# A change to a kernel

A Trainium2 kernel in raw Bass. Each change is traced through the code before it is run; then its result is given, and at the end why.

## The inputs

From the reference program:

~~~python
D_MODEL = 1024
BATCH = 1
SEQ = 512
DEPTH = 2
GRID_W = 64
CTX_LEN = 256
N_MIXERS = 2
D_FF = 4 * D_MODEL
N_MOD = 6
NORM_EPS = 1e-6
MLA_HEADS = 8
MLA_NOPE = 128
MLA_ROPE = 64
MLA_V = 128
MLA_Q_RANK = 384
MLA_KV_RANK = 256
ROPE_BASE = 10000.0
Q_BLOCK = 128
GLA_HEADS = 4
GLA_DK = D_MODEL // 2 // GLA_HEADS
GLA_DV = D_MODEL // GLA_HEADS
GLA_GATE_RANK = 16
GLA_TAU = 16.0
GLA_CHUNK = 64
N_MIXERS_2 = 4
DN_ALPHA = (2.0 * DEPTH) ** 0.25
DN_BETA = (8.0 * DEPTH) ** -0.25
LN_EPS = 1e-5
GDN_HEADS = 8
GDN_DK = D_MODEL // GDN_HEADS
GDN_DV = D_MODEL // GDN_HEADS
GDN_CONV = 4
GDN_CHUNK = 64
RET_HEADS = 4
RET_DK = D_MODEL // RET_HEADS
RET_DV = 2 * D_MODEL // RET_HEADS
RET_CHUNK = 128
RET_ROPE_BASE = 10000.0
GMLP_CHUNK = 128
GMLP_WIDTH = 2 * D_MODEL
GMLP_GROUPS = 8
SB_HEADS = 16
SB_DH = D_MODEL // SB_HEADS
SB_BLOCK = 128
FFN_HIDDEN = ((8 * D_MODEL // 3 + 255) // 256) * 256
FFN_CONV = 3
F32 = jnp.float32
_drawn_inputs = setup_inputs
def setup_inputs(seed=0):
    out = dict(first_inputs(seed))
    for name, value in second_inputs(seed + 1).items():
        if name != "x":
            out[name + "_2"] = value
    return out
def setup_inputs(seed=0):
    import zlib
    import numpy as np
    out = dict(_drawn_inputs(seed))
    spreads = {}
    factors = {'mla_g_q': 8.0,
     'mla_g_kv': 5.35,
     'gla_b_gate': 3.069,
     'gla_g_o': 51.139,
     'cond_b_2': 34.928,
     'ada_b_2': 4.539,
     'ffn_conv_b_2': 8.0,
     'gdn_norm_w_2': 21.352}
    for name, (base, spread) in spreads.items():
        noise = np.random.default_rng([zlib.crc32(name.encode()), seed]).standard_normal(out[name].shape)
        drawn = base * np.exp(spread * noise) if base else spread * noise
        out[name] = jnp.asarray(drawn.astype(out[name].dtype))
    for name, factor in factors.items():
        out[name] = (out[name] * factor).astype(out[name].dtype)
    return out
~~~

## The kernel

This version passes the check below. Parts that the changes do not touch are left out, as marked.

~~~python
import numpy as np
import concourse.bass as bass
from concourse import mybir
from contextlib import ExitStack
ACT = mybir.ActivationFunctionType
ALU = mybir.AluOpType
F32 = mybir.dt.float32
F32R = mybir.dt.float32r
U32 = mybir.dt.uint32
XY = mybir.AxisListType.XY
P = 128
D = 1024
DB = D // P
CTX, SEQ = 256, 512
T = CTX + SEQ
# ... lines 16 to 20 left out
MLA_H, NOPE, ROPE, Q_RANK, KV_RANK = 8, 128, 64, 384, 256
# ... lines 22 to 91 left out
for _k, (_s, _n) in enumerate([
    ("h0", 8), ("cq", 3), ("ckv", 2), ("y0", 8), ("h0m", 8), ("y0m", 8),
# ... lines 94 to 99 left out
class Steps:
    def __init__(self, eng, sem):
        self.eng, self.sem, self.n, self.it, self.per, self.local = eng, sem, 0, None, 0, 0
    def did(self, ins):
        ins.then_inc(self.sem, 1)
        if self.it is None:
# ... lines 106 to 108 left out
    def settle(self, but=0):
        v = self.n - but if self.it is None else self.it * self.per + (self.n + self.local - but)
        self.eng.wait_ge(self.sem, v)
# ... lines 112 to 116 left out
def first_and_second_block(nc, A, out):
    ctx = ExitStack()
    with ctx:
# ... lines 120 to 129 left out
        xT = sb("xT", [P, DB, T])
# ... lines 131 to 137 left out
        ln_col = sb("ln_col", [P, 3, 2, DB])
        eps = sb("eps", [P, 2])
        sq = sb("sq", [P, 2, T])
        rstd = sb("rstd", [P, T])
# ... lines 142 to 149 left out
        with ExitStack() as plain:
            def first(name, shape, dt=F32):
                return plain.enter_context(nc.sbuf_tensor(name, shape, dt))
            hT = first("hT", [P, DB, T])
            arena = first("arena", [P, FFB * T])
            wring = [first(f"wring{s}", [P, 4096]) for s in range(2)]
        with ExitStack() as plain:
            first("hT_", [P, DB, T])
            first("before_x_hi", [P, 2 * DB * T])
            x_hi_seq = first("x_hi_seq", [P, DB, SEQ], F32R)
# ... lines 160 to 285 left out
        r_v = hT[:, :, 0:CTX].rearrange("p (t a) n -> p t a n", a=2)
        r_gate = xT[:, :, 0:CTX].rearrange("p (e a) n -> p e a n", a=2)
        mod_acc = tab.rearrange("p (s v n) -> p s v n", s=2, v=2)
        mod_w = [rows_or_mod[:, 0, :], rows_or_mod[:, 1, :], rstd[:, 0:MOD_N], mod_acc[:, 1, 1, :]]
        mod_psum = sc[:, 1, 1, :]
        first_w = [rows_or_mod[:, 0, :], rows_or_mod[:, 1, :], tab[:, 1408:1408 + MOD_N], first_slot]
        cond_acc = rstd[:, 0:256]
# ... lines 293 to 308 left out
        x_high, x_split = sem("x_high"), sem("x_split")
# ... lines 310 to 312 left out
        ln_cols = sem("ln_cols")
# ... lines 314 to 316 left out
        dve_step, act_step = sem("dve_step"), sem("act_step")
# ... lines 318 to 330 left out
        n_mul, h_ready = sem("n_mul"), sem("h_ready")
# ... lines 332 to 373 left out
        def half_cols(stage, j):
            return HALF_COLS.get((stage, j), HALF_COLS[stage])
        def parts(s, k, n):
            return [w[s][:, 0:k * n].rearrange("p (k n) -> p k n", k=k) for w in (w_hi, w_lo)]
        def in_two(a):
            return a.rearrange("p (a n) -> p a n", a=2)
        def x_hole(k):
            return x_hi_holes[:, :, k * T:k * T + CTX]
        def x_parts(n, k):
            if n == T:
                return [(h, HALF, x_hi[:, k, t], x_lo[:, k, t]) for h, t in ((0, slice(0, HALF)), (1, slice(HALF, T)))]
            return [(0, n, x_hi_seq[:, k, :], x_lo[:, k, CTX:T])]
        def seq_parts(k):
            return [(0, SEQ, x_hi[:, k, CTX:T], x_lo[:, k, CTX:T])]
        def hole_parts(k):
            return [(0, SEQ, x_hole(k), x_lo[:, k, CTX:T])]
        def out_parts(stage, k):
            if stage == "mla_out":
                return [(h, HALF, x_lo[:, k, t], attn_lo[:, k, t]) for h, t in ((0, slice(0, HALF)), (1, slice(HALF, T)))]
            if stage == "ret_out":
                hi = x_lo[:, k, CTX:T] if k < DB else x_hi_seq[:, k - DB, :]
# ... lines 395 to 409 left out
        def ln_square(b):
            return sums[:, 2, :] if b % 2 == 0 else rstd[:, 0:SEQ]
# ... lines 412 to 554 left out
        def _(pool):
# ... lines 556 to 573 left out
            for phase, ready in enumerate((16, 32, 40)):
# ... lines 575 to 578 left out
                pool.wait_ge(n_mul, ready)
# ... lines 580 to 587 left out
        def _(pe):
# ... lines 589 to 599 left out
            def block_ready(k, after):
                if after is not None:
                    pe.wait_ge(h_ready, after + k + 1)
# ... lines 603 to 644 left out
            def end_sums(name, stage, i):
                emptied(pe, stage, *divmod(DB - 1, UNITS[stage]))
                pe.matmul(sc[:, 0, 1, :], ones, xT[:, DB - 1, CTX:T], start=False, stop=True).then_inc(n_mean, 1)
                pe.wait_ge(n_sq, NORMS[name][1] + DB)
                pe.matmul(sc[:, 0, 0, :], ones, ln_square(DB - 1), start=False, stop=True).then_inc(n_used, 1)
            seq_h = lambda k: hT[:, k, CTX:T]
            all_h = lambda k: hT[:, k, :]
# ... lines 652 to 680 left out
            for h in range(2):
                last = pe.matmul(sc[:, 0, h, 0:HALF], ones, rstd[:, h * HALF:(h + 1) * HALF], start=True, stop=True)
# ... lines 683 to 807 left out
            def split_product(u, w, m, k, x, start, stop, rows=P):
                for h, n, hi, lo in x:
                    for i, (a, b) in enumerate(((0, hi), (0, lo), (1, hi))):
                        o = u[0:rows, h, 0:n] if len(b.shape) == 2 else in_two(u[:, h, 0:n])
# ... lines 812 to 1212 left out
            with pe.Fori(0, RET_H) as it:
# ... lines 1214 to 1226 left out
                for g in range(2):
                    w = split_group(S, it, 2 + g, DB, 256)
                    for t in range(LT):
# ... lines 1230 to 1234 left out
                        for k in range(DB):
                            if t == 0 and k == DB // 2:
                                second_half(S, it, 2 + g)
                            hi, lo = x_hi_seq[:, k, tok], x_lo[:, k, CTX + t * P:CTX + (t + 1) * P]
# ... lines 1239 to 1267 left out
                    last = pe.matmul(unit(S, 10)[:, 0, :], ones, r_o[:, b, :], start=b == 0, stop=b == 3)
                last.then_inc(acc_ready, 1)
                claim(pe, S, it, 11)
                for b in range(4):
                    pe.wait_ge(r_sq, it * 4 + b + 1)
                    last = pe.matmul(unit(S, 11)[:, 0, :], ones, r_sqr[:, b, :], start=b == 0, stop=b == 3)
                last.then_inc(acc_ready, 1)
            out_proj("ret_out", 2 * DB, 1, norm=("ln1", 2))
            ffn(1)
            pe.wait_ge(x_ready, 64)
            for t in range(LT):
                if t >= 2:
                    pe.wait_ge(o_moved, t - 1)
                for b in range(DB):
                    last = pe.transpose(flat(sc[:, t % 2])[:, b * P:(b + 1) * P],
                                        xT[:, b, CTX + t * P:CTX + (t + 1) * P], ident)
                last.then_inc(o_turned, 1)
        @block.scalar
        def _(act):
            st = Steps(act, act_step)
            f = act.activation
            LN_EXP, SILU, SIGMOID = "natural_log_exp_and_others", "silu_and_others", "sigmoid_and_others"
            def functions(name):
                act.preload_act_table_set(name)
            def squares(name, src, n, ready=None):
                _, b0, nb = NORMS[name]
                for b in range(nb):
                    if ready is not None:
                        ready(b)
                    if name in ADDED:
                        act.wait_ge(n_used, b0 + (b if b != 1 else 0))
                    elif b0 + b >= 2:
                        act.wait_ge(n_used, b0 + b - 1)
                    f(squared(name, b)[:, 0:n], src(b), ACT.Square).then_inc(n_sq, 1)
            def deviation(name, n, width, e=0):
                k, b0, nb = NORMS[name]
                act.wait_ge(n_used, b0 + nb)
                i, o = (sc[:, 0, :, 0:HALF], halves(rstd)) if n == T else (sc[:, 0, 0, 0:n], rstd[:, 0:n])
                st.did(f(o, i, ACT.Ln, scale=1.0 / width, bias=eps[:, e:e + 1]))
                st.settle()
                f(o, o, ACT.Exp, scale=-0.5).then_inc(n_std, 1)
            def high_input(n, b, h0, holes=False):
                act.wait_ge(h_ready, h0 + b + 1)
                if holes:
                    f(x_hole(b), in_two(hT[:, b, CTX:T]), ACT.Copy).then_inc(x_high, 1)
                else:
                    f(x_hi[:, b, :] if n == T else x_hi_seq[:, b, :], hT[:, b, T - n:T], ACT.Copy).then_inc(x_high, 1)
            def affine(l, q, n, mul0, split=False):
                for b in range(DB):
                    act.wait_ge(n_mul, mul0 + b + 1)
                    if n == T:
                        f(hT[:, b, 0:CTX], hT[:, b, 0:CTX], ACT.Identity, scale=dcol[:, l, q, b, 1:2],
                          bias=mod[:, l, 24 * (q // 2) + b, 1:2])
                    f(hT[:, b, CTX:T], hT[:, b, CTX:T], ACT.Identity, scale=dcol[:, l, q, b, 0:1],
                      bias=mod[:, l, 24 * (q // 2) + b, 0:1]).then_inc(h_ready, 1)
                    if split:
                        high_input(n, b, mul0)
            def modulate(l, q, x0):
                for b in range(DB):
                    act.wait_ge(x_ready, x0 + b + 1)
                    f(hT[:, b, CTX:T], xT[:, b, CTX:T], ACT.Identity, scale=dcol[:, l, q, b, 0:1],
                      bias=mod[:, l, 24 * (q // 2) + b, 0:1]).then_inc(h_ready, 1)
# ... lines 1330 to 1338 stand in the diff
                    f(xT[:, b, CTX:T], xT[:, b, CTX:T], ACT.Identity, scale=col("ln_g_2", (2 * l + i) * DB + b),
                      bias=col("ln_b_2", (2 * l + i) * DB + b)).then_inc(x_ready, 1)
            def x_at(b0, seq=False):
                return lambda b: act.wait_ge(x_ready, b0 + b + 1)
            def y_at(stage):
                def at(b):
                    if b in (2, 4):
                        high_weights(stage, 0, b // 2 + 1)
                    emptied(act, stage, 0, b)
                return at
            def const(dst, src, s):
                act.dma_start(dst, src).then_inc(s, 16)
            const(base_tab[:, :], A["tab_base"], first_in)
            for sources, loads in ((first_sources, first_in), (later_sources, later_in)):
                for name, src in sources:
                    t, r, rows = VEC[name]
                    const(vrow[r:r + rows, t, :], src, loads)
            const(tab[:, 0:1408], A["tab_mla"], tab_in)
            functions(SILU)
            act.wait_ge(first_cols, 1)
            f(cs[:, :, 0], vec("c", 0, DB), ACT.Silu)
            f(cs[:, :, 1], vec("c_ctx", 0, DB), ACT.Silu).then_inc(c_ready, 1)
            functions(LN_EXP)
            for b in range(DB):
                act.wait_ge(x_turned, b + 1)
                f(xT[:, b, :], flat(sc[:, b % 2])[:, 0:T], ACT.Copy).then_inc(x_moved, 1)
            act.wait_ge(relu_free, 2)
            act.wait_ge(x_moved, DB)
            squares("h0", lambda b: xT[:, b, :], T)
            deviation("h0", T, D)
            act.wait_ge(mod_ready, 1)
            affine(0, 0, T, 0)
            squares("cq", lambda b: cq[:, b, :], T, lambda b: emptied(act, "mla_in", 0, b))
            deviation("cq", T, Q_RANK)
            squares("ckv", lambda b: ckv[:, b, :], T, lambda b: emptied(act, "mla_in", 0, 3 + b))
            act.wait_ge(lat_ready, 3)
            deviation("ckv", T, KV_RANK)
            scale = (NOPE + ROPE) ** -0.5
            S = "mla_pair"
            with act.Fori(0, MLA_H // 2) as it:
                def turned(n):
                    nk = 2 if n % QT < 2 else KT
                    u = 10 + 2 * n
                    finished(act, S, it, u)
                    if nk == 2:
                        i, o = unit(S, u)[:, 0, 0:CTX], probT[:, n % 2, 0:CTX]
                    else:
                        i, o = flat(unit(S, u))[:, 0:T], probT[:, n % 2, :]
                    free(f(o, i, ACT.Copy), S, u)
                for n in range(2 * QT):
                    act.wait_ge(p_max, it * 12 + n + 1)
                    if n % QT < 2:
                        w, i, o = CTX, sc[:, n % 2, 0, 0:CTX], prob[:, n % 2, 0:CTX]
                    else:
                        w, i, o = T, sc[:, n % 2, :, 0:HALF], halves(prob[:, n % 2, :])
                    f(o, i, ACT.Exp, bias=small[:, n % 2, 1:2], scale=scale,
                      accum_out=small[:, n % 2, 2:3]).then_inc(p_exp, 1)
                    if n:
                        turned(n - 1)
                    act.wait_ge(p_inv, it * 12 + n + 1)
                    f(prob[:, n % 2, 0:w], prob[:, n % 2, 0:w], ACT.Copy, scale=small[:, n % 2, 3:4]).then_inc(p_ready, 1)
                turned(2 * QT - 1)
# ... lines 1401 to 1444 left out
            x_all = lambda b: xT[:, b, :]
            x_seq = lambda b: xT[:, b, CTX:T]
# ... lines 1447 to 1469 left out
            def head_deviation(done):
                act.wait_ge(gss_ready, done)
                st.did(f(rstd[:, 0:SEQ], sc[:, 1, 0, :], ACT.Ln, scale=1.0 / GLA_DV, bias=eps[:, 0:1]))
                st.settle()
                f(rstd[:, 0:SEQ], rstd[:, 0:SEQ], ACT.Exp, scale=-0.5).then_inc(gdev_ready, 1)
            def gla_head(it, first, final):
                q, k, z = (0, 1, 2) if first else (2, 3, 0)
                def queries():
                    finished(act, S, it, q)
                    free(f(g_q, unit(S, q)[:, 0, :], ACT.Copy, scale=P ** -0.5), S, q)
# ... lines 1480 to 1482 left out
                def logs():
                    for d in range(2):
# ... lines 1485 to 1487 left out
                        st.settle()
                        st.did(f(l, l, ACT.Exp, scale=-1.0))
                        st.settle()
                        f(l, l, ACT.Ln, bias=1.0).then_inc(gl_ready, 1)
                def decays(d):
                    act.wait_ge(gG_ready, it * 2 + d + 1)
                    f(g_qt[:, d, :], g_G[:, CTX:T], ACT.Exp, scale=1 / 16)
                    f(g_kt[:, d, :], g_G[:, CTX:T], ACT.Exp, scale=-1 / 16)
                    f(g_ke[:, d, :], g_z[:, d, :], ACT.Exp, scale=1 / 16)
                    f(g_et[:, d, :], g_tot[:, d, :], ACT.Exp, scale=1 / 16).then_inc(gE_ready, 1)
# ... lines 1498 to 1561 left out
            st.did(f(sq[0:GDN_H, 0, 0:SEQ], rstd[0:GDN_H, 0:SEQ], ACT.Abs))
            st.settle()
            st.did(f(sq[0:GDN_H, 0, 0:SEQ], sq[0:GDN_H, 0, 0:SEQ], ACT.Exp, scale=-1.0))
            st.settle()
            f(sq[0:GDN_H, 0, 0:SEQ], sq[0:GDN_H, 0, 0:SEQ], ACT.Ln, bias=1.0).then_inc(d_ga, 1)
# ... lines 1567 to 1571 left out
            with act.Fori(0, GDN_H // 2) as it:
# ... lines 1573 to 1589 left out
                for j, y in ((1, d_U), (2, d_Y)):
                    finished(act, S, it, j)
                    free(f(y, unit(S, j), ACT.Ln, bias=eps[:, 0:1]), S, j)
                finished(act, S, it, 3)
                free(f(d_gcR, unit(S, 3), ACT.Copy), S, 3)
                for j, y in ((1, d_U), (2, d_Y)):
                    emptied(act, S, it, j)
                    f(y, y, ACT.Exp, scale=-0.5).then_inc(d_len, 1)
# ... lines 1598 to 1623 left out
                free(f(d_Y, unit(S, 27), ACT.Ln, scale=1.0 / P, bias=eps[:, 0:1]), S, 27)
                emptied(act, S, it, 27)
                f(d_Y, d_Y, ACT.Exp, scale=-0.5).then_inc(d_len, 1)
            def ln_squares(name, i, stage, blocks):
                _, b0, _ = NORMS[name]
                for b in blocks:
# ... lines 1630 to 1635 left out
                    f(ln_square(b), xT[:, b, CTX:T], ACT.Square).then_inc(n_sq, 1)
            def ln_deviation(name, i, between=None):
                act.wait_ge(n_mean, 2 * i + 2)
                f(x_total, sc[:, 0, 1, :], ACT.Square, scale=D ** -0.5).then_inc(d_squared, 1)
# ... lines 1640 to 1642 left out
                st.did(f(rstd[:, 0:SEQ], sums[:, 2, :], ACT.Ln, scale=1.0 / D, bias=eps[:, 1:2]))
                st.settle()
                f(rstd[:, 0:SEQ], rstd[:, 0:SEQ], ACT.Exp, scale=-0.5).then_inc(n_std, 1)
                if between:
                    high_weights(*between, (1,))
            def down_highs(i, follows):
                stage, name, n = f"ffn{i}_down", f"ln{i}f", 2 * i + 1
                at = {9: (0, 1), 10: (2, 3), 12: (4,), 14: (5,)}
                for g in range(1, 16):
                    ln_squares(name, n, stage, at.get(g, ()))
# ... lines 1653 to 1686 left out
            act.wait_ge(ln_cols, 1)
# ... lines 1688 to 1692 left out
            act.wait_ge(ln_cols, 3)
            modulate_normed(1, 40, 48, False)
            S = "ret_head"
            def ret_head(it, final):
                for i in range(2):
                    high_weights(S, it, 1 + i)
                    finished(act, S, it, i)
                    free(f(r_raw[:, i], unit(S, i), ACT.Copy, scale=(1.0, RET_DK ** -0.5)[i]), S, i)
# ... lines 1701 to 1721 left out
                free(f(rstd[:, 0:SEQ], unit(S, 11)[:, 0, :], ACT.Ln, scale=1.0 / RET_DV, bias=eps[:, 0:1]), S, 11)
                emptied(act, S, it, 11)
                f(rstd[:, 0:SEQ], rstd[:, 0:SEQ], ACT.Exp, scale=-0.5).then_inc(r_dev, 1)
# ... lines 1725 to 1731 left out
            for j in range(2, 8):
                ln_squares("ln1", 2, "ret_out", {5: (0, 1, 2), 6: (3,), 7: (4,)}.get(j, ()))
# ... lines 1734 to 1744 left out
        def _(dve):
            st = Steps(dve, dve_step)
            tt, ts, stt, cp = dve.tensor_tensor, dve.tensor_scalar, dve.scalar_tensor_tensor, dve.tensor_copy
            MUL, ADD, SUB, MIN, MAX = ALU.mult, ALU.add, ALU.subtract, ALU.min, ALU.max
# ... lines 1749 to 1751 left out
            def add_square(name, b, n):
# ... lines 1753 to 1756 left out
                tt(sq[:, 0, 0:n], sq[:, 0, 0:n], sq[:, 1, 0:n], ADD).then_inc(n_used, 1 if b > 1 else 2)
            def over_deviation(out, n, x0=None, holes=False):
                for b in range(DB):
                    tt(out[:, b, T - n:T], xT[:, b, T - n:T], rstd[:, 0:n], MUL).then_inc(n_mul, 1)
                    if x0 is not None and b >= 2:
                        low_input(n, b - 2, x0, holes)
                if x0 is not None:
                    low_input(n, DB - 2, x0, holes)
                    low_input(n, DB - 1, x0, holes)
            def normed(name, n, x0=None):
                deviation_of(name)
                over_deviation(hT, n, x0)
            def residual(name, n, l, q, y):
                deviation_of(name)
                st.did(tt(y[:, 0], y[:, 0], rstd[:, 0:n], MUL))
                for b in range(DB):
                    if b + 1 < DB:
                        st.did(tt(y[:, b + 1], y[:, b + 1], rstd[:, 0:n], MUL))
                    st.settle(int(b + 1 < DB))
                    if n == T:
                        stt(xT[:, b, 0:CTX], y[:, b, 0:CTX], dcol[:, l, q, b, 1:2], xT[:, b, 0:CTX], MUL, ADD)
                    stt(xT[:, b, CTX:T], y[:, b, n - SEQ:n], dcol[:, l, q, b, 0:1], xT[:, b, CTX:T],
                        MUL, ADD).then_inc(x_ready, 1)
# ... lines 1780 to 1792 left out
            for b in range(1, DB):
                dve.wait_ge(n_sq, b + 1)
                if b == 1:
                    tt(rstd[:, :], sq[:, 0], sq[:, 1], ADD).then_inc(n_used, 2)
                else:
                    dve.wait_ge(n_used, b)
                    tt(rstd[:, :], rstd[:, :], sq[:, b % 2], ADD).then_inc(n_used if b < DB - 1 else h0_summed, 1)
            def modulation(l, i0, i1, nv, src=None):
                if src is None:
                    src = mod_psum[:, MOD_AT:MOD_AT + 48 * nv].rearrange("p (i v) -> p i v", v=nv)
                o = src[:, i0 * DB:i1 * DB]
                for v in range(nv):
                    b = vec("ada_b" if l < 2 else "ada_b_2", 48 * (l % 2) + i0 * DB, (i1 - i0) * DB)
                    st.did(tt(mod[:, l, i0 * DB:i1 * DB, v], o[:, :, v], b, ADD))
                st.settle()
                for q, (m, plus) in enumerate(((1, 1.0), (2, 0.0), (4, 1.0), (5, 0.0))):
                    if not i0 <= m < i1:
                        continue
                    for v in range(nv):
                        src = mod[:, l, m * DB:(m + 1) * DB, v]
                        if l < 2:
                            last = stt(dcol[:, l, q, :, v], src, plus, vec("norm_g", (4 * l + q) * DB, DB), ADD, MUL)
                        else:
                            last = ts(dcol[:, l, q, :, v], src, 1.0, 1.0 if plus else 1.0 / ALPHA, ADD, MUL)
                last.then_inc(mod_ready, 1)
                norms = {2: [(0, 2)], 3: [(1, 0), (2, 2)]}.get(l, [])
                for i, q in norms:
                    dve.wait_ge(mod_ready, l + 2)
                    g, b = (vec(name, i * DB, DB) for name in ("ln_g_2", "ln_b_2"))
                    st.did(tt(ln_col[:, i, 0, :], g, dcol[:, l, q, :, 0], MUL))
                    st.did(tt(ln_col[:, i, 1, :], b, dcol[:, l, q, :, 0], MUL))
                    st.settle()
                    tt(ln_col[:, i, 1, :], ln_col[:, i, 1, :], mod[:, l, 12 * q:12 * q + DB, 0], ADD).then_inc(ln_cols, 1)
            def mod_piece(phase, it, p, vs):
# ... lines 1827 to 1833 left out
                for j, v in enumerate(vs):
                    a = mod_acc[:, i % 2, j, :]
                    if k == 0:
                        ins = ts(a, mod_w[s], cs[:, k, v:v + 1], None, MUL)
                    else:
                        ins = stt(a, mod_w[s], cs[:, k, v:v + 1], a, MUL, ADD)
                ins.then_inc(mod_used[s], 1)
            def first_products(s, i, k, ins=None):
                for v in range(2):
                    a = first_acc[:, i % 2, v, :]
                    if k == 0:
                        ins = ts(a, first_w[s], cs[:, k, v:v + 1], None, MUL)
                    else:
                        ins = stt(a, first_w[s], cs[:, k, v:v + 1], a, MUL, ADD)
# ... lines 1848 to 1856 left out
            def in_attention(it, p):
# ... lines 1858 to 1867 left out
                for i in range(2):
                    c = col("c_2", 2 * (p - DB) + i)
                    if p == DB and i == 0:
                        ins = ts(cond_acc, w[:, i], c, None, MUL)
                    else:
                        ins = stt(cond_acc, w[:, i], c, cond_acc, MUL, ADD)
                    if i == 0:
                        st.did(ins)
                        st.settle()
# ... lines 1877 to 1881 left out
            normed("h0", T)
# ... lines 1883 to 1905 left out
            st.settle()
            for e in range(2):
                h = slice(64 * e, 64 * e + 64)
                cp(krope[h, e, 0:CTX], qraw[h, 0:CTX])
                last = tt(krope[h, e, CTX:T], qr[h, CTX:T], ktmp[h, :], ADD)
            last.then_inc(krope_ready, 1)
            for name, x, nb, g in (("cq", cq, 3, "mla_g_q"), ("ckv", ckv, 2, "mla_g_kv")):
                deviation_of(name)
                for b in range(nb):
                    stt(x[:, b, :], x[:, b, :], col(g, b), rstd[:, :], MUL, MUL).then_inc(lat_ready, 1)
            S = "mla_pair"
            scale = (NOPE + ROPE) ** -0.5
            with dve.Fori(0, MLA_H // 2) as it:
# ... lines 1919 to 1926 left out
                cp(qr[:, 0:CTX], qraw[:, 0:CTX])
                st.did(tt(qr[:, CTX:T], qraw[:, CTX:T], rcos, MUL))
                for j in range(2):
                    finished(dve, S, it, 8 + j)
                    free(tt(ktmp[:, 256 * j:256 * j + 256], unit(S, 8 + j)[:, 0, 0:256],
                            rsin[:, 256 * j:256 * j + 256], MUL), S, 8 + j)
                emptied(dve, S, it, 8)
                emptied(dve, S, it, 9)
                st.settle()
                tt(qr[:, CTX:T], qr[:, CTX:T], ktmp, ADD).then_inc(qrope_ready, 1)
                def weighed(n):
                    u = 11 + 2 * n
                    finished(dve, S, it, u)
                    free(cp(attn[:, bass.ds(it * 2 + n // QT, 1), (n % QT) * P:(n % QT) * P + P],
                            unit(S, u)[:, 0:1, 0:P]), S, u)
                for n in range(2 * QT):
                    t, s = n % QT, n % 2
                    dve.wait_ge(s_ready, it * 12 + n + 1)
                    i = sc[:, s, 0:1, 0:CTX] if t < 2 else sc[:, s, :, 0:HALF]
                    st.did(dve.tensor_reduce(small[:, s, 0:1], i, XY, MAX))
                    st.settle()
                    ts(small[:, s, 1:2], small[:, s, 0:1], -scale, None, MUL).then_inc(p_max, 1)
                    if n >= 2:
                        weighed(n - 2)
                    dve.wait_ge(p_exp, it * 12 + n + 1)
                    dve.reciprocal(small[:, s, 3:4], small[:, s, 2:3]).then_inc(p_inv, 1)
                    if n < DB:
                        in_attention(it, n)
                    elif n < DB + 2:
                        in_attention(it, 2 * n - DB)
                        in_attention(it, 2 * n - DB + 1)
                weighed(2 * QT - 2)
                weighed(2 * QT - 1)
            st.leave(MLA_H // 2)
            dve.wait_ge(first_summed, FIRST_CHUNKS + 2 * (MLA_H // 2))
            tt(cs[:, :, 2], mod_psum[:, COND_AT:COND_AT + DB], vec("cond_b", 0, DB), ADD).then_inc(cond_moved, 1)
            modulation(0, 2, 6, 2)
            dve.wait_ge(mod_ready, 2)
            dve.memset(mod_acc[:, 0, 0, 0:1], 0.0).then_inc(mod_summed, 1)
            def out_lows(stage, src):
                for b in range(len(src)):
                    dve.wait_ge(o_high, OUT0[stage] + b + 1)
                    x = out_parts(stage, b)
                    hi, lo = (x_lo[:, b, :], attn_lo[:, b, :]) if stage == "mla_out" else x[0][2:4]
                    tt(lo, src[b], hi.bitcast(F32), SUB).then_inc(o_split, 1)
            def out_y(stage, n, y, name):
                for j in range(8):
                    finished(dve, stage, 0, j)
                    if n == T:
                        ins = cp(halves(y[:, j, :]), unit(stage, j)[:, :, 0:HALF])
                    else:
                        ins = cp(y[:, j, :], unit(stage, j)[:, 0, :])
                    free(ins, stage, j)
                    if j in (2, 4):
                        split_weights(stage, 0, j // 2 + 1)
                    if 1 <= j < 7:
                        add_square(name, j, n)
            def split_weights(stage, it, j):
                s = (GROUP0[stage] + j) % 2
                n = half_cols(stage, j)
                for h in range(2):
# ... lines 1988 to 1995 stand in the diff
                hi = x_hi[:, b, :] if n == T else x_hi_seq[:, b, :]
                tt(x_lo[:, b, T - n:T], hT[:, b, T - n:T], hi.bitcast(F32), SUB).then_inc(x_split, 1)
            def mlp(i, n):
                S = f"mlp{i}"
                dve.wait_ge(e_ready, 1)
                dve.wait_ge(y_cleared, i + 1)
                def quarter(it, last):
                    for u in range(16):
                        if 2 * u < MOD_PIECES[i]:
                            mod_piece(i, it, 2 * u, ((0, 1), (2,))[i])
                        if u % 2 == 0 and u < 14:
                            split_weights(S, it, u // 2 + 1)
                        elif u == 14 and not last:
                            split_weights(S, it + 1, 0)
                        if u < 8:
                            dve.wait_ge(hid_high, it * 8 + (32 * i + u + 1))
                            tt(hid_lo[:, u, 0:n], relu[:, u % 2, 0:n], hid_hi[:, u, 0:n].bitcast(F32),
                               SUB).then_inc(relu_free, 1)
                        else:
                            finished(dve, S, it, u)
                            if n == T:
                                y = halves(y_mlp[:, u - 8, :])
                                ins = tt(y, y, unit(S, u)[:, :, 0:HALF], ADD)
                            else:
                                y = y_mlp[:, u - 8, 0:n]
                                ins = tt(y, y, unit(S, u)[:, 0, 0:n], ADD)
                            free(ins, S, u)
                            for b in {13: (1, 2, 3, 4), 14: (5, 6)}.get(u, ()) if last else ():
                                add_square(f"y{i}m", b, n)
                        if 2 * u < MOD_PIECES[i]:
                            mod_piece(i, it, 2 * u + 1, ((0, 1), (2,))[i])
                with dve.Fori(0, 3) as it:
                    quarter(it, False)
                quarter(3, True)
                dve.wait_ge(mod_summed, 1 + MOD_CHUNKS * (i + 1))
                modulation(i + 1, 0, 6, 2 - i)
                dve.wait_ge(mod_ready, 3 + i)
            split_weights("mla_out", 0, 0)
            out_lows("mla_out", [attn[:, b, :] for b in range(MLA_H)])
            split_weights("mla_out", 0, 1)
            out_y("mla_out", T, y_mla, "y0")
            residual("y0", T, 0, 1, y_mla)
            split_weights("mlp0", 0, 0)
            normed("h0m", T, 0)
            mlp(0, T)
            for j in range(2):
                split_weights("gla_head", 0, j)
            dve.wait_ge(gate1_high, 1)
            tt(gate1_lo[:, :, :], gate1, gate1_hi[:, :, :].bitcast(F32), SUB).then_inc(gate1_split, 1)
            residual("y0m", T, 0, 3, y_mlp)
            normed("h1", T, DB)
            dve.memset(g_AT[:, :, :], 0.0).then_inc(g_done, 1)
            dve.wait_ge(g_done, 1)
            dve.wait_ge(tab_in, 32)
            S = "gla_head"
            c64 = lambda a: a.rearrange("p (c n) -> p c n", n=64)
            tri = tri_fb.bitcast(U32).rearrange("p (d n) -> p d n", d=2).unsqueeze(2).to_broadcast([P, 2, LT, P])
            order = ([0, 1, 2, 3, 4], [1, 0, 5, 4, 3])
            def head_out(h2, done):
                dve.wait_ge(gdev_ready, done)
                for b in range(2):
                    st.did(stt(g_o[:, b, :], g_o[:, b, :], col("gla_g_o", b), rstd[:, 0:SEQ], MUL, MUL))
                st.settle()
                tt(g_out[:, h2, :], g_o, g_r, MUL).then_inc(g_done, 1)
            def gla_head(it, first, final):
                q, k, z = (0, 1, 2) if first else (2, 3, 0)
                def gates():
                    for d in range(2):
                        finished(dve, S, it, z + d)
                        free(ts(halves(g_z[:, d, :]), unit(S, z + d)[:, :, 0:HALF], dyncol("gla_b_gate", it * 1 + 4 * d), None, ADD), S, z + d)
# ... lines 2066 to 2068 left out
                def decays(d):
# ... lines 2070 to 2072 left out
                    st.settle()
                    if d == 1:
                        dve.wait_ge(gE_ready, it * 2 + 1)
                    st.did(dve.tensor_tensor_scan(g_G, keep64, g_g, 0.0, MUL, ADD))
                    st.settle()
                    st.did(cp(g_tot[:, d, :], c64(g_G)[:, :, 63]))
                    if d == 1:
                        st.did(tt(g_g, g_G, g_g, SUB))
                        st.settle()
                        st.did(tt(c64(g_G), g_tot[:, 1, :].unsqueeze(2).to_broadcast([P, 12, 64]), c64(g_g), SUB))
                    st.settle()
                    tt(c64(g_z[:, d, :]), g_tot[:, d, :].unsqueeze(2).to_broadcast([P, 12, 64]), c64(g_G), SUB).then_inc(gG_ready, 1)
                def decayed(d):
# ... lines 2086 to 2091 left out
                    st.settle()
# ... lines 2093 to 2128 left out
                for d in range(2):
                    finished(dve, S, it, 10 + d)
                    for i in range(4):
# ... lines 2132 to 2134 left out
                        else:
                            ins = stt(g_S[:, d, i, :], g_S[:, d, i - 1, :], g_dec[:, d, order[d][i]:order[d][i] + 1], p, MUL, ADD)
                        if i == 3:
                            free(ins, S, 10 + d)
                        else:
                            st.did(ins)
                            st.settle()
                finished(dve, S, it, 12)
                for d in range(2):
                    emptied(dve, S, it, 10 + d)
                    ins = stt(g_S[:, d, 4, :], g_S[:, d, 3, :], g_dec[:, d, order[d][4]:order[d][4] + 1], unit(S, 12)[:, d, 0:256], MUL, ADD)
# ... lines 2146 to 2175 left out
            free(ts(rstd[0:GDN_H, 0:SEQ], unit("gdn_gate", 0)[0:GDN_H, 0, :], a_dt[:, 1:2], None, ADD), "gdn_gate", 0)
            dve.wait_ge(d_ga, 2)
            st.did(stt(rstd[0:GDN_H, 0:SEQ], rstd[0:GDN_H, 0:SEQ], 0.0, sq[0:GDN_H, 0, 0:SEQ], MAX, ADD))
            st.settle()
            st.did(ts(rstd[0:GDN_H, 0:SEQ], rstd[0:GDN_H, 0:SEQ], a_dt[:, 2:3], -1.0, MUL, MUL))
            st.settle()
            dve.wait_ge(tab_in, 48)
            dve.tensor_tensor_scan(d_row[:, 1, :], keep128[0:GDN_H, :], rstd[0:GDN_H, 0:SEQ], 0.0, MUL, ADD).then_inc(d_rows, 1)
# ... lines 2184 to 2193 left out
            st.did(ts(d_col[:, 2], d_col[:, 2], -1.0, None, MUL))
            st.settle()
# ... lines 2196 to 2202 left out
            with dve.Fori(0, GDN_H // 2) as it:
                st.enter(it, 28)
                for r, x in enumerate((d_LT[0:GDN_H], d_Lm[0:GDN_H, 0])):
                    for e in range(2):
                        ins = ts(x[:, e, :], d_row[:, 1 - r, :], ident[0:GDN_H, bass.ds(it * 2 + e, 1)], None, MUL)
                    ins.then_inc(d_masked, 1)
                def convolve(j, x):
# ... lines 2210 to 2213 left out
                    for tap in (3, 0, 1, 2):
                        for e in range(2):
                            w = dyncol("gdn_conv_w", it * 2 + (24 * tap + 8 * j + e))
                            s = d_cp[:, min(j, 1), e, tap:tap + SEQ]
                            if tap == 3:
                                ins = ts(x[:, e, :], s, w, None, MUL)
                            else:
                                ins = stt(x[:, e, :], s, w, x[:, e, :], MUL, ADD)
# ... lines 2222 to 2225 left out
                        if tap != 2:
                            st.settle()
# ... lines 2228 to 2232 left out
                for e in range(2):
                    for c in range(LT):
                        t = slice(c * P, (c + 1) * P)
                        last = ts(d_ET[:, e, t], d_gcR[:, e, t], colh(1, c, it, e), 0.0, SUB, MIN)
# ... lines 2237 to 2245 left out
                st.settle()
                st.did(tt(chunks(d_ET), chunks(d_ET), c8(causal), MUL))
                st.settle()
# ... lines 2249 to 2268 left out
                for l in range(1, 7):
                    if l == 1:
                        finished(dve, S, it, 7)
                        for e in range(2):
                            for c in range(LT):
                                t = slice(c * P, (c + 1) * P)
                                last = ts(d_kend[:, e, t], unit(S, 7)[:, e, t], colh(3, c, it, e), None, MUL)
# ... lines 2276 to 2297 left out
                for c in range(LT):
                    t, j = slice(c * P, (c + 1) * P), 11 + 4 * c
                    finished(dve, S, it, j)
                    for e in range(2):
                        ins = stt(d_r[:, e, :], unit(S, j)[:, e, 0:P], colh(2, c, it, e), d_V[:, e, t], MUL, ADD)
                        if e:
                            free(ins, S, j)
                        else:
                            st.did(ins)
                    emptied(dve, S, it, j)
                    st.settle()
                    for e in range(2):
                        ins = ts(d_r[:, e, :], d_r[:, e, :], colh(0, c, it, e), None, MUL)
                    ins.then_inc(d_rr, 1)
                    finished(dve, S, it, j + 3)
                    for e in range(2):
                        ins = stt(d_S[:, e, :], d_S[:, e, :], colh(4, c, it, e), unit(S, j + 3)[:, e, 0:P], MUL, ADD)
                    free(ins, S, j + 3)
                    emptied(dve, S, it, j + 3)
                dve.wait_ge(d_len, it * 3 + 3)
                st.did(stt(d_o, d_o, col("gdn_norm_w", 0), d_Y, MUL, MUL))
                st.settle()
                tt(d_out[:, bass.ds(it * 2, 2), :], d_o, d_z, MUL).then_inc(d_done, 1)
            st.leave(GDN_H // 2)
            def add_residual(stage, l, q, x0, name, i, before, after, phase=None):
                _, b0, _ = NORMS[name]
                x = lambda b: xT[:, b, CTX:T]
                def center(b):
                    stt(x(b), sc[:, 0, 1, :], -1.0 / (2 * P), x(b), MUL, ADD).then_inc(n_cent, 1)
                def add_squares(b):
                    dve.wait_ge(n_sq, b0 + b + 1)
                    if b == 1:
                        tt(sq_total, ln_square(0), ln_square(1), ADD).then_inc(n_used, 2)
                    else:
                        dve.wait_ge(n_used, b0 + b)
                        tt(sq_total, sq_total, ln_square(b), ADD).then_inc(n_used, 1)
                def splits(groups):
                    for group in groups:
                        split_weights(*group)
                dve.wait_ge(x_ready, x0)
                for j in range(DB):
                    splits(before.get(j, ()))
                    at = divmod(j, UNITS[stage])
                    if j >= 3:
                        dve.wait_ge(n_cent, DB * i + j + 1)
                    finished(dve, stage, *at)
                    free(stt(x(j), unit(stage, at[1])[:, 0, :], dcol[:, l, q, j, 0:1], x(j), MUL, ADD), stage, at[1])
                    emptied(dve, stage, *at)
                    if j == 1:
                        tt(x_total, x(0), x(1), ADD).then_inc(x_added, 1)
                    elif j == 2:
                        dve.wait_ge(n_mean, 2 * i + 1)
                        for b in range(4):
                            center(b)
                    elif 3 <= j < 7:
                        center(j + 1)
                        if j == 3:
                            dve.wait_ge(n_cent, DB * i + 3)
                            ins = tt(x_total, x(2), x(3), ADD)
                        else:
                            st.settle()
                            ins = tt(x_total, x_total, x(j), ADD)
                        if j < 6:
# ... lines 2361 to 2377 stand in the diff
                dve.wait_ge(d_squared, i + 1)
                dve.wait_ge(n_used, b0 + DB)
                tt(sums[:, 2, :], sc[:, 0, 0, :], x_total, SUB).then_inc(n_var, 1)
                for b in range(3):
                    center(b)
# ... lines 2383 to 2398 stand in the diff
                    for p in range(DB):
                        mod_piece(2, MOD_CHUNKS - 1, p, (2,))
                split_weights(stage, 0, 1)
                before = {b: [(stage, *divmod(2 * b + 2, 4))] for b in range(7)}
                after = {b: [(stage, *divmod(2 * b + 3, 4))] for b in range(7)}
                add_residual(stage, l, 3, x0, f"ln{i}f", 2 * i + 1, before, after, 2 if i == 0 else None)
            def ffn(i):
                up = f"ffn{i}_up"
                def pair(it, last):
                    def pieces(p0):
                        for p in range(p0, p0 + 4 if i == 0 else p0):
                            mod_piece(2, it, p, (2,))
                    pieces(0)
                    split_weights(up, it, 1)
                    pieces(4)
                    emptied(dve, up, it, 0)
                    for tap in (2, 0, 1):
                        for b in range(2):
                            w = dyncol(f"conv_w{i}", it * 2 + (HIDB * tap + b))
                            s = gpad[:, b, tap:tap + SEQ]
                            if tap == 2:
                                ins = ts(gconv[:, b, :], s, w, dyncol("conv_b", it * 2 + (HIDB * i + b)), MUL, ADD)
                            else:
                                ins = stt(gconv[:, b, :], s, w, gconv[:, b, :], MUL, ADD)
                            if tap != 1:
                                st.did(ins)
                        if tap != 1:
                            st.settle()
                    ins.then_inc(f_conv, 1)
                    if not last:
                        split_weights(up, it + 1, 0)
                    else:
                        split_weights(f"ffn{i}_down", 0, 0)
                    dve.wait_ge(f_silu, it * 1 + (HIDB // 2 * i + 1))
                    finished(dve, up, it, 1)
                    h = hid2[:, bass.ds(it * 2, 2), :]
                    free(tt(h, gsilu, unit(up, 1), MUL), up, 1)
                    dve.wait_ge(h2_high, it * 1 + (HIDB // 2 * i + 1))
                    tt(wide_lo[:, bass.ds(it * 2, 2), :], h, hid2_hi[:, bass.ds(it * 2, 2), :].bitcast(F32), SUB).then_inc(h2_split, 1)
                with dve.Fori(0, HIDB // 2 - 1) as it:
                    st.enter(it, 2 * 2)
                    pair(it, False)
                st.leave(HIDB // 2 - 1)
                pair(HIDB // 2 - 1, True)
            split_weights("gdn_out", 0, 0)
            out_lows("gdn_out", [d_out[:, b, :] for b in range(GDN_H)])
            split_weights("gdn_out", 0, 1)
            add_residual("gdn_out", 2, 1, 32, "ln0", 0, {},
                         {2: [("gdn_out", 0, 2)], 4: [("gdn_out", 0, 3)], 6: [("ffn0_up", 0, 0)]})
            layer_norm("ln0", 0, DB * 3, True)
            dve.memset(gpad[:, :, 0:2], 0.0).then_inc(f_conv, 1)
            ffn(0)
            down_residual(0, 2, 40)
            layer_norm("ln0f", 1, DB * 4, False, ("ret_head", 0, 0))
            dve.memset(r_tmp[:, :, 0:1], 0.0).then_inc(r_done, 1)
            dve.wait_ge(r_done, 1)
            dve.wait_ge(rtab_in, 16)
            tcos, tsin = r_tab[:, 0, :], r_tab[:, 1, :]
            S = "ret_head"
            def ret_head(it, final):
                for i in range(2):
# ... lines 2460 to 2467 left out
                    st.settle()
                    tt(oa, oa, r_tmp[:, 0, :], SUB)
                    tt(ob, ob, r_tmp[:, 1, :], ADD).then_inc(r_rotd, 1)
# ... lines 2471 to 2495 left out
                for b in range(4):
                    ins = stt(r_o[:, b, :], unit(S, 10)[:, 0, :], -1.0 / RET_DV, r_o[:, b, :], MUL, ADD)
# ... lines 2498 to 2502 left out
                st.did(tt(r_o, r_o, rstd[:, 0:SEQ].unsqueeze(1).to_broadcast([P, 4, SEQ]), MUL))
                st.settle()
# ... lines 2505 to 2580 left out
~~~

## The check

Each version is built for the chip and then run in the instruction-level simulator with its race detector on. The run must end, and the outputs must be finite and agree with the reference within bounds. A version can fail by a data race, a semaphore race, a deadlock, NaN or inf, wrong values, a read of memory that it has not written, or a refusal by the build. The simulator fills memory that was never written with NaN and refuses most reads of bytes that still belong to an earlier tile. The race detector takes semaphore waits and drains, with what follows from them, as order. Queue order serves between TensorE's matmuls and transposes, except in the row-tile case below; on another engine it does not order a compute instruction's write after an earlier compute instruction's read, whatever the distance. It also counts as data races, when nothing orders them, two engines on one PSUM bank and 32-partition quadrant, reads included; two matmuls from different row tiles of one tiling mode into one bank and quadrant; and two Pool instructions in which different Q7 cores both read or both write the same 16 partitions, the cores being counted from each operand's start partition. A wait on an engine's compute instruction covers its earlier compute instructions. Most reads of SBUF or PSUM bytes last written under another tensor's name are refused, padding included.

## Change 1, to the kernel above

~~~diff
--- before.py
+++ after.py
@@ -1330,9 +1330,9 @@
             def modulate_normed(i, mul0, h0, holes):
                 for b in range(DB):
                     act.wait_ge(n_mul, mul0 + b + 1)
-                    f(hT[:, b, CTX:T], xT[:, b, CTX:T], ACT.Identity, scale=ln_col[:, i, 0, b:b + 1],
-                      bias=ln_col[:, i, 1, b:b + 1]).then_inc(h_ready, 1)
-                    high_input(SEQ, b, h0, holes)
+                    x = xT[:, b, CTX:T]
+                    f(x_hole(b) if holes else x_hi_seq[:, b, :], in_two(x) if holes else x, ACT.Identity,
+                      scale=ln_col[:, i, 0, b:b + 1], bias=ln_col[:, i, 1, b:b + 1]).then_inc(x_high, 1)
             def layer_norm_out(l, i, mul0):
                 for b in range(DB):
                     act.wait_ge(n_mul, mul0 + b + 1)
@@ -1988,8 +1988,11 @@
                     c = slice(h * n, (h + 1) * n)
                     dve.wait_ge(w_high, half_group(stage, it, j, h))
                     tt(w_lo[s][:, c], wring[s][:, c], w_hi[s][:, c].bitcast(F32), SUB).then_inc(w_split, 1)
-            def low_input(n, b, x0, holes=False):
+            H0 = 40
+            def low_input(n, b, x0, holes=False, h0=None):
                 dve.wait_ge(x_high, x0 + b + 1)
+                if h0 is not None:
+                    dve.wait_ge(h_ready, h0 + b + 1)
                 if holes:
                     tt(in_two(x_lo[:, b, CTX:T]), in_two(hT[:, b, CTX:T]), x_hole(b).bitcast(F32), SUB).then_inc(x_split, 1)
                     return
@@ -2361,17 +2364,18 @@
                             st.did(ins)
                         else:
                             ins.then_inc(x_added, 1)
-                    for b in {3: (1,), 4: (2,), 5: (3,), 6: (5,)}.get(j, ()):
+                    for b in {3: (1,), 4: (2,), 5: (3,), 6: (5, 6)}.get(j, ()):
                         add_squares(b)
                     splits(after.get(j, ()))
-                    for b in {5: (4,), 6: (6,)}.get(j, ()):
-                        add_squares(b)
+                    if j == 5:
+                        add_squares(4)
                     if phase and j == 5:
                         dve.wait_ge(mod_summed, 1 + MOD_CHUNKS * (phase + 1))
                         modulation(phase + 1, 0, 6, 1)
                         dve.wait_ge(mod_ready, 3 + phase)
             def layer_norm(name, i, x0=None, holes=False, follows=None):
                 _, b0, _ = NORMS[name]
+                h0 = H0 + DB * i
                 def center(b):
                     st.did(stt(xT[:, b, CTX:T], sc[:, 0, 1, :], -1.0 / D, xT[:, b, CTX:T], MUL, ADD))
                 dve.wait_ge(n_mean, 2 * i + 2)
@@ -2383,16 +2387,22 @@
                 if follows:
                     split_weights(*follows)
                 deviation_of(name)
+                if x0 is not None:
+                    dve.wait_ge(ln_cols, (1, 3, 3)[i])
                 for b in range(DB):
+                    if b:
+                        st.settle(min(2, DB - 1 - b))
+                    tt(xT[:, b, CTX:T], xT[:, b, CTX:T], rstd[:, 0:SEQ], MUL).then_inc(n_mul, 1)
                     if b + 3 < DB:
                         center(b + 3)
-                    st.settle(min(3, DB - 1 - b))
-                    tt(xT[:, b, CTX:T], xT[:, b, CTX:T], rstd[:, 0:SEQ], MUL).then_inc(n_mul, 1)
-                    if x0 is not None and b >= 2:
-                        low_input(SEQ, b - 2, x0, holes)
+                    if x0 is not None:
+                        dve.wait_ge(n_mul, 8 * (4 + i) + b + 1)
+                        ts(hT[:, b, CTX:T], xT[:, b, CTX:T], ln_col[:, i, 0, b:b + 1], ln_col[:, i, 1, b:b + 1],
+                           MUL, ADD).then_inc(h_ready, 1)
+                        if b:
+                            low_input(SEQ, b - 1, x0, holes, h0)
                 if x0 is not None:
-                    low_input(SEQ, DB - 2, x0, holes)
-                    low_input(SEQ, DB - 1, x0, holes)
+                    low_input(SEQ, DB - 1, x0, holes, h0)
             def down_residual(i, l, x0):
                 stage = f"ffn{i}_down"
                 if i == 0:
~~~

### Trace

1. The hunks.
- Hunk 1, ACT `modulate_normed`: the Identity now writes the high part directly (`x_hole(b)` or `x_hi_seq[:, b, :]`) from `xT` and increments `x_high`. The `hT` write, its `h_ready` increment and the `high_input` call are removed.
- Hunk 2, DVE `low_input`: `H0 = 40` and an optional wait `h_ready >= h0 + b + 1`.
- Hunk 3, `add_residual`: `add_squares(6)` at j = 6 moves ahead of `splits(after...)`; `add_squares(4)` stays at j = 5. Touches `n_sq`, `n_used`, `sq_total`.
- Hunk 3, `layer_norm`: `h0 = H0 + DB * i`.
- Hunk 4, `layer_norm`: new `ln_cols` wait; settle moves to `min(2, DB-1-b)` and is skipped for b = 0; `center(b+3)` moves behind the multiply; DVE writes `hT` with `ts` and increments `h_ready`; `low_input` lags by 1.

2. The `dve_step` count. `center(b)` is `st.did(stt(xT[:, b, CTX:T], sc[:, 0, 1, :], -1.0 / D, xT[...], MUL, ADD))`. Let N be `st.n` before `for b in range(3): center(b)`. Centers 0, 1, 2 bring the count to N+1, N+2, N+3. Center b always brings it to N+b+1. `settle(but)` waits `dve_step >= n - but`.
- b = 1: center(3) was issued in trip 0, n = N+4, but = 2, wait N+2, which is center(1). Correct.
- b = 4: center(6) issued in trip 3, n = N+7, wait N+5 = center(4). Correct.
- b = 5: n = N+8, but = 2, wait N+6 = center(5). b = 6: but = 1, N+7. b = 7: but = 0, N+8. Correct.
- b = 0: old code issued center(3), then `settle(3)` waited N+1. New code has `if b:` and no settle.

3. Is the read of `xT[:, 0]` by `tt(xT[:, 0], xT[:, 0], rstd, MUL)` still ordered after center(0)? The Trainium skill page "VectorE: DVE Perf Modes" warns that the per-op drain does not make a same-engine read-after-write safe; the detector takes only waits and drains. The waits between center(0) and that multiply:
- `split_weights(*follows)`, only when `follows` is given: waits on `w_high`, an ACT semaphore.
- `deviation_of(name)`: its body is left out; it is the counterpart of `n_std`, incremented by ACT's `Exp` in `ln_deviation`.
- `dve.wait_ge(ln_cols, ...)`: DVE's own increments, from `modulation`.
Does `n_std` follow center(0)? ACT's `Ln` reads `sums[:, 2, :]`, written by `tt(sums[:, 2, :], sc[:, 0, 0, :], x_total, SUB).then_inc(n_var, 1)`. That instruction is issued before center(0). ACT's knowledge of DVE therefore reaches the `n_var` instruction and no further; the wait itself is in lines 1640 to 1642, left out. Nothing printed in `ln_deviation` waits on `dve_step` or on anything DVE issues after the centers.

4. The `ln_cols` wait as a possible cover. `ln_cols` rises in `modulation`: l = 2 gives one increment, l = 3 gives two, total 3. l = 2 runs at the end of `mlp(1, ...)` through `modulation(i + 1, ...)`; l = 3 runs in `add_residual` of ffn0_down at j = 5 (`phase` = 2). For ln0 (i = 0) the wait for 1 points at the l = 2 instruction, issued long before ln0's centers. For ln0f (i = 1) value 3 is reached inside `down_residual(0, ...)`, before the layer norm. The waits are satisfiable and order the `ln_col` read, but they cover only instructions older than center(0).

5. First occurrence: `layer_norm("ln0", 0, DB * 3, True)` has `follows = None`. DVE issues `n_var` tt, center(0), center(1), center(2), `deviation_of`, the `ln_cols` wait, then the multiply of block 0. On the printed lines no wait names center(0)'s completion (N+1) or any later DVE instruction. The multiply reads and writes `xT[:, 0, CTX:T]`, which center(0) writes: unordered read-after-write on DVE. For ln0f, ACT's `high_weights` for the `follows` group has unseen waits, which does not alter the ln0 case, met first.

6. `n_mul` constant `8 * (4 + i) + b + 1`. Pool waits `n_mul` at 16, 32, 40; four `normed` calls (h0, h0m, h1 and the second MLP's) give 32, ln0 runs 33 to 40, ln0f 41 to 48. ACT's `modulate_normed(1, 40, 48, False)` has mul0 = 40 = 8·(4+1). They agree. The wait orders the `ts` after the multiply of the same block: b = 0, i = 0 waits 33; b = 7 waits 40.

7. `h_ready` count. The old ACT call for i = 1 used h0 = 48 = 40 + 8·1, matching `H0 + DB * i`. Per norm, eight increments move from ACT to DVE, so totals hold as long as every `modulate_normed` call pairs with a `layer_norm` with `x0`; the later calls are left out. `low_input(SEQ, 0, 24, True, 40)` waits `x_high >= 25` and `h_ready >= 41`, the `ts` of block 0. The last call waits 48. Are ACT's earlier increments (up to 40, from `modulate`) ordered before DVE's? DVE has since consumed PE results that depend on those blocks; no printed line suggests an overlap.

8. A second hazard: DVE now reads `xT[:, b]` in the `ts`, while ACT's `layer_norm_out` rewrites `xT[:, b]` in place after `act.wait_ge(n_mul, mul0 + b + 1)`. That wait covers the multiply of block b, not the `ts` issued after it. If `layer_norm_out` follows `modulate_normed` on ACT, ACT has passed `n_mul >= 40`, covering the `ts` of blocks 0 to 6; the `ts` of block 7 comes after multiply 40. For b = 7 the wait is again 40, so the write to `xT[:, 7]` is ordered after that `ts` only if an intervening ACT wait supplies it. The call order is left out; this is a possible race, later than step 5.

9. Values and operands. The high part comes from ACT's fused multiply-add, the full value from DVE; `x_lo = hT - hi` absorbs any difference, so the sum equals DVE's value. Two fp32 pointer scalars from SBUF share a dtype, as the `ts` in `ffn` form needs. ACT already wrote F32R outputs with the same access patterns. PE's readers of `x_hi` wait through `x_split`, unseen; `x_split` still follows `x_high`.

10. Hunk 3. `add_squares(6)` waits `n_sq >= b0 + 7` before `splits(after[6])`. Could ACT need that split before squaring block 6? In `down_highs`, `at` places squares 0 to 5 among groups up to 15; block 6 follows the loop in lines left out. For ffn down, `after[6]` is group 15, whose split waits on ACT's `w_high`, not the reverse. ACT's square 6 needs block 6 emptied, which DVE did earlier in j = 6, and `n_used` from `add_squares` of lower blocks, all issued before. No cycle shows in the printed lines.

11. Weighing. Counts in steps 6 and 7 agree, and no deadlock appears in steps 4 or 10. Step 5 is a missing order on every schedule, reached in ln0 at b = 0: the settle that covered center(0) is gone and the remaining waits trace back only to instructions issued before it. Step 8 is a possible second race. The forecast is a data race on `xT[:, 0, CTX:T]` between center(0) and the first multiply by `rstd`.

Verdict before the run: it fails with a data race (chance of passing: 14 in 100).

### Result

The version failed with a data race.

~~~text
RaceCondition: Single-core race (core 0)
READ(xT) without proper synchronization with prior op WRITE(xT) which is DVE instruction #1960, but this READ is only synchronized with DVE instructions through #1959.
Prior Instruction I-14083 : DVE TensorScalarPtr out=[dt.float32@xT_set+256:[[6144, 128], [1, 512]]] in=[dt.float32@sc_set+512:[[2048, 128], [1, 512]], -0.0009765625, dt.float32@xT_set+256:[[6144, 128], [1, 512]]] op0=AluOpType.mult reverse0=False op1=AluOpType.add reverse1=False apply_transpose=False is_tensor_scalar_addr=False is_scalar_tensor_tensor=True is_tensor_tensor_scan=False negate_second_output=False  update:S[dve_step]++1
Current Instruction I-14088 : DVE TensorTensor wait:S[ln_cols]>=1 out=[dt.float32@xT_set+256:[[6144, 128], [1, 512]]] in=[dt.float32@xT_set+256:[[6144, 128], [1, 512]], dt.float32@rstd_set:[[768, 128], [1, 512]]] op=AluOpType.mult  update:S[n_mul]++1
~~~

## Trying a fix

Step 5 found this: DVE #1960 is `center(0)`, and I-14088, the first `rstd` multiply, is synchronized only through #1959. Settling at b = 0 must supply N+1. Step 8's in-place write needs the same care: `layer_norm_out` must wait for both readers, on `h_ready` and `x_high`.

~~~diff
--- before.py
+++ after.py
@@ -1337,4 +1337,7 @@
                 for b in range(DB):
                     act.wait_ge(n_mul, mul0 + b + 1)
+                    if 2 * l + i < 3:
+                        act.wait_ge(h_ready, mul0 + 8 + b + 1)
+                        act.wait_ge(x_high, mul0 - 8 + b + 1)
                     f(xT[:, b, CTX:T], xT[:, b, CTX:T], ACT.Identity, scale=col("ln_g_2", (2 * l + i) * DB + b),
                       bias=col("ln_b_2", (2 * l + i) * DB + b)).then_inc(x_ready, 1)
@@ -2391,6 +2394,5 @@
                     dve.wait_ge(ln_cols, (1, 3, 3)[i])
                 for b in range(DB):
-                    if b:
-                        st.settle(min(2, DB - 1 - b))
+                    st.settle(min(2, DB - 1 - b))
                     tt(xT[:, b, CTX:T], xT[:, b, CTX:T], rstd[:, 0:SEQ], MUL).then_inc(n_mul, 1)
                     if b + 3 < DB:
~~~

At b = 0 the count is N+3, so `settle(2)` waits N+1, which is `center(0)`; later trips are unchanged. For ln0, `mul0` is likely 32, giving `h_ready` 41 to 48 and `x_high` 25 to 32, in line with DVE's constants. A left-out call with another order or base could deadlock, and a left-out reader of `hT` or `xT` could still race. The printed counts agree, so a pass is likelier than not. Chance of passing: 74 in 100.

The patched version passed the check.

The run confirms the settle at b = 0, not a chip's behaviour, where it was not run. The settle cures the reported fault; whether the two ACT waits were needed as well rests on left-out lines. "`layer_norm_out` must wait for both readers" is not shown: no message named that write, and the two waits, never tested alone, guess at left-out calls. They order ACT's in-place write after DVE's `ts` and after ACT's own Identity, the second reader of `xT`. If the write directly follows `modulate_normed` with no left-out wait between, `n_mul` at 40 leaves the `ts` of block 7 and the Identities of blocks 6 and 7 uncovered. The change otherwise stays whole.

## Why change 1 failed

The rule is the check's: a same-engine read needs a wait or drain that covers the write, and queue order does not count on DVE. Before the change, `st.settle(min(3, DB - 1 - b))` ran in every trip, after `center(b + 3)`, and so covered the center of the block about to be multiplied, block 0 included.

On a chip the harm is unclear (not run). The Trainium skill page "VectorE: DVE Perf Modes" reports stale same-engine reads between consecutive ops, removed by one intervening DVE op. Here `center(1)` and `center(2)` lie between. The checker grants no such distance, so the two disagree.

The trace in hindsight. Steps 2 to 5 decided it, and they hold. Step 3 rested on the left-out `deviation_of` and ACT's wait in `ln_deviation`; the message settles that they do not cover the center. Step 3 cited the skill warning without its note that one intervening DVE op removes the stale read. Step 6 inferred a fourth `normed` call from Pool's 32. Steps 7, 9 and 10 leaned on left-out lines. Step 8 named only DVE's `ts` as a reader and missed ACT's own Identity in `modulate_normed`: it reads `xT` too, the removed `high_input` call held the `h_ready` wait that had covered that read, and queue order on ACT does not order the later write. Step 8's possible race is neither shown nor excluded by the printed runs: the first stopped at block 0, and the patched version already carries the added waits. An ordering wait may also stand among the left-out lines.

To carry over. When a loop's settle is moved or skipped on the first trip, work out the step value that each block's in-place read needs. Check that trip 0 still has a wait or drain reaching the write issued before the loop, since waits routed through another engine cover this engine's own writes only as far as that engine's waits had reached.
